# A change to a kernel

A Trainium2 kernel in Tile. Each change is traced through the code before it is run; then its result is given, and at the end why.

## The inputs

From the reference program:

~~~python
D_MODEL = 1024
BATCH = 1
SEQ = 256
DEPTH = 2
N_MEM = 256
D_FF = 2816
EPS = 1e-6
GLA_HEADS = 4
GLA_DK = D_MODEL // 2 // GLA_HEADS
GLA_DV = D_MODEL // GLA_HEADS
GLA_GATE_RANK = 16
GLA_GATE_TAU = 16.0
GLA_CHUNK = 64
MLA_HEADS = 8
MLA_Q_RANK = 384
MLA_KV_RANK = 256
MLA_NOPE = 128
MLA_ROPE = 64
MLA_DV = 128
ROPE_BASE = 10000.0
Q_BLOCK = 128
MEM_HEADS = 4
MEM_DH = 128
MEM_Q_WIDTH = MEM_HEADS * MEM_DH
MIX_WIDTH = D_MODEL + MEM_Q_WIDTH
GLA_WIDTHS = (GLA_HEADS * GLA_DK, GLA_HEADS * GLA_DK, GLA_HEADS * GLA_DV,
              GLA_GATE_RANK, GLA_HEADS * GLA_DV, MEM_Q_WIDTH)
GLA_IN = sum(GLA_WIDTHS)
GLA_SPLITS = tuple(int(c) for c in np.cumsum(GLA_WIDTHS)[:-1])
MLA_WIDTHS = (MLA_Q_RANK, MLA_KV_RANK, MLA_ROPE, MEM_Q_WIDTH)
MLA_IN = sum(MLA_WIDTHS)
MLA_SPLITS = tuple(int(c) for c in np.cumsum(MLA_WIDTHS)[:-1])
N_GLA = (DEPTH + 1) // 2
N_MLA = DEPTH // 2
DEPTH_2 = 1
D_MIX = D_MODEL
D_LRU = D_MIX // 2
LRU_HEADS = 8
CONV_WIDTH = 4
LRU_C = 8.0
def setup_inputs(seed=0):
    out = dict(first_inputs(seed))
    for name, value in second_inputs(seed + 1).items():
        if name != "x":
            out[name + "_2"] = value
    return out
def setup_inputs(seed=0):
    import zlib
    import numpy as np
    out = dict(_drawn_inputs(seed))
    spreads = {}
    factors = {'ffn1_norm': 3.083,
     'ffn2_norm': 3.936,
     'mem_norm': 7.709,
     'memq_norm': 8.0,
     'memk_norm': 8.0,
     'gla_out_norm': 4.093,
     'mla_q_norm': 8.0,
     'mla_kv_norm': 8.0,
     'mla_qn_norm': 8.0,
     'mla_qr_norm': 8.0,
     'mla_kn_norm': 8.0,
     'mla_kr_norm': 8.0,
     'norm1_g_2': 4.01,
     'conv_b_2': 3.542,
     'lru_ba_f_2': 29.041,
     'lru_bx_f_2': 27.014,
     'lru_ba_b_2': 33.028,
     'lru_bx_b_2': 21.443,
     'norm2_g_2': 4.974,
     'normf_g_2': 22.856}
    for name, (base, spread) in spreads.items():
        noise = np.random.default_rng([zlib.crc32(name.encode()), seed]).standard_normal(out[name].shape)
        drawn = base * np.exp(spread * noise) if base else spread * noise
        out[name] = __import__('jax').numpy.asarray(drawn.astype(out[name].dtype))
    for name, factor in factors.items():
        out[name] = (out[name] * factor).astype(out[name].dtype)
    return out
~~~

## The kernel

This version passes the check below. Parts that the changes do not touch are left out, as marked.

~~~python
from collections import deque
from contextlib import ExitStack
import numpy as np
import concourse.bass as bass
import concourse.tile as tile
from concourse import mybir
F32 = mybir.dt.float32
F32R = mybir.dt.float32r
I32 = mybir.dt.int32
AF = mybir.ActivationFunctionType
OP = mybir.AluOpType
AX = mybir.AxisListType
P = 128
S = 256
D = 1024
KD = 8
# ... lines 17 to 64 left out
def _pack(I):
    A = {}
    A["xT"] = np.ascontiguousarray(I["x"][0].reshape(S, KD, P).transpose(2, 1, 0))
    A["memT"] = np.ascontiguousarray(I["mem"][0].reshape(S, KD, P).transpose(2, 1, 0))
# ... lines 69 to 77 left out
    A["g_qk"] = np.ascontiguousarray(
        _ws(g[:, :1024]).reshape(4, 2, P, KD, P).transpose(0, 2, 1, 3, 4)).reshape(4, P, 2048)
    A["g_v"] = _rows2(g[:, 1024:2048])
    low = np.zeros((P, KD, P), np.float32)
    low[:, :, :16] = g[:, 2048:2064].reshape(KD, P, 16).transpose(1, 0, 2)
    A["g_low"] = low.reshape(1, P, 1024)
    A["g_r"] = np.ascontiguousarray(
        _ws(g[:, 2064:3088]).reshape(4, 2, P, KD, P).transpose(0, 2, 1, 3, 4)).reshape(4, P, 2048)
# ... lines 86 to 95 left out
    A["w_in2"] = np.ascontiguousarray(
        _ws(I["w_in_2"]).reshape(6, 2, P, KD, P).transpose(0, 2, 1, 3, 4)).reshape(6, P, 2048)
# ... lines 98 to 106 left out
    A["e_gate"] = np.ascontiguousarray(I["w_gate_2"]).reshape(NE, KD, P, 2048)
    A["e_up"] = np.ascontiguousarray(I["w_up_2"]).reshape(NE, KD, P, 2048)
# ... lines 109 to 129 left out
    cst[:, o:o + w] = I["w_router_2"].reshape(KD, P, NE).transpose(1, 0, 2).reshape(P, P)
# ... lines 131 to 155 left out
        self.slot = None
# ... lines 157 to 164 left out
class Step:
    def __init__(self, act, dve, f, pe=0.0, need=(), key=None, lat=0.0, da=False, free=False):
        self.act, self.dve, self.f, self.pe, self.key, self.lat, self.da, self.free = act, dve, f, pe, key, lat, da, free
        self.need = (need,) if isinstance(need, str) else need
class Build:
# ... lines 170 to 177 left out
    def task(self, fn, pieces=(), units=(), **k):
        self.tasks.append(Task(fn, pieces, units, **k))
    def stream(self, *steps):
        self.streams.append([max(self.t_act, self.t_dve), deque(steps)])
    def mark(self, key):
        self.done[key] = max(self.t_act, self.t_dve)
    def account(self, act, dve, pe=0.0, ready=0.0, da=False, lat=0.0):
# ... lines 185 to 188 left out
        for eng, c in ((("t_dve", dve / 2), ("t_act", act), ("t_dve", dve / 2)) if da else (("t_act", act), ("t_dve", dve))):
# ... lines 190 to 193 left out
        return t + lat
# ... lines 195 to 198 left out
    def emit_step(self, st):
        x = st[1].popleft()
        st[0] = self.account(x.act, x.dve, x.pe, self.ready(st[0], x), x.da, x.lat)
        x.f()
        if x.key:
            self.done[x.key] = st[0]
    def ready(self, t, x):
        return max([0.0 if x.free else t] + [self.done[k] for k in x.need])
    def drip(self):
        go = True
        while go:
            go = False
            for st in self.streams:
# ... lines 212 to 215 left out
                t = self.t_pe if x.pe else self.t_dve if x.da or not x.act else self.t_act
# ... lines 217 to 224 left out
    def ensure(self, *keys):
        for key in keys:
            if key in self.done:
                continue
            for st in self.streams:
                if any(x.key == key for x in st[1]):
                    while key not in self.done:
                        self.ensure(*st[1][0].need)
                        self.emit_step(st)
                    break
            else:
                raise AssertionError(key)
    def flush(self):
        for st in self.streams:
            while st[1]:
                self.ensure(*st[1][0].need)
# ... lines 241 to 260 left out
    def split(self, p, free):
        nc = self.nc
        assert p.unit.tile is not None
        raw = p.unit.tile[:, p.off:p.off + p.w]
        t = self.split_p.tile([P, 2, 1024], F32R, name="ws", tag="ws", bufs=SPLIT_BUFS)
        p.H, p.L = t[:, 0, :p.w], t[:, 1, :p.w]
        nc.scalar.copy(p.H, raw)
        nc.vector.tensor_tensor(p.L, raw, p.H.bitcast(F32), op=OP.subtract)
# ... lines 269 to 311 left out
    def ws_task(self, pieces, fn, cur):
        def go():
            ps = self.ps().rearrange("p (a t) -> p a t", a=2)
            n = len(pieces)
            first = True
            xH, xL = cur["hH"], cur["hL"]
            for k in range(KD):
                for s, p in enumerate(pieces):
                    H = p.H.rearrange("p (k m) -> p k m", k=KD)
                    L = p.L.rearrange("p (k m) -> p k m", k=KD)
                    self.mm3(ps[:, s], H[:, k], L[:, k], xH[:, k], xL[:, k], first, k == KD - 1 and s == n - 1)
                    first = False
                if self.mid and k == self.mid[0][0]:
                    self.mid.popleft()[1]()
            if "bc" in cur:
                fn(ps)
                return
            if "wait" not in cur:
                cur["wait"] = []
                self.mid.append((4, lambda: self.norm_tok(cur)))
                self.mid.append((1, lambda: self.norm_bc(cur)))
            cur["wait"].append(lambda: fn(ps))
        self.task(go, pieces)
        return self.tasks[-1]
    def rows_tasks(self, pieces, kper, width, nblk, banks, cur, fn, at=None):
        st = {}
        nk = len(pieces) * kper
        nw = width // nblk
        for i, p in enumerate(pieces):
            def go(i=i, p=p):
                if i == 0:
                    st["b"] = {(m, n): banks(m, n) for m in range(2) for n in range(nblk)}
                H = p.H.rearrange("p (k n) -> p k n", k=kper)
                L = p.L.rearrange("p (k n) -> p k n", k=kper)
                xH, xL = cur["hH"], cur["hL"]
                for kk in range(kper):
                    k = i * kper + kk
                    for m in range(2):
                        ms = slice(m * P, (m + 1) * P)
                        for n in range(nblk):
# ... lines 352 to 354 left out
                            mm(o, xH[:, k, ms], H[:, kk, ns], start=(k == 0), stop=False)
                            mm(o, xH[:, k, ms], L[:, kk, ns], start=False, stop=False)
                            mm(o, xL[:, k, ms], H[:, kk, ns], start=False, stop=(k == nk - 1))
                if i == len(pieces) - 1:
                    fn(st["b"])
            self.task(go, [p])
# ... lines 361 to 365 left out
    def norm_bank(self, b, gname, hH, hL, st):
        nc, x = self.nc, self.x
        for c in (2 * b, 2 * b + 1):
            g = self.col(gname, c)
            nc.scalar.activation(hH[:, c], x[:, c], AF.Copy, scale=g)
            nc.vector.scalar_tensor_tensor(hL[:, c], x[:, c], g, hH[:, c].bitcast(F32), op0=OP.mult, op1=OP.subtract)
        self.sq_bank(b, st)
    def sq_bank(self, b, st):
        nc, x = self.nc, self.x
        sq = self.h_p.tile([P, 512], F32, name="sq", tag="sq", bufs=2)
# ... lines 376 to 378 left out
        else:
            if b == 1:
                st["acc"] = self.h_p.tile([P, 512], F32, name="sqa", tag="sqa", bufs=1)
# ... lines 382 to 417 left out
        nc.scalar.copy(bc, ps[:, :S])
        return bc
    def x_bank(self, b, y, factor):
        nc = self.nc
        xv = self.x[:, 2 * b:2 * b + 2].rearrange("p a t -> p (a t)")
        if factor == 1.0:
            nc.vector.tensor_tensor(xv, y, xv, op=OP.add)
        else:
            nc.vector.scalar_tensor_tensor(xv, y, factor, xv, op0=OP.mult, op1=OP.add)
    def new_h(self):
        hH = self.h_p.tile([P, KD, S], F32R, name="hH", tag="hH", bufs=1)
        hL = self.h_p.tile([P, KD, S], F32R, name="hL", tag="hL", bufs=1)
        return hH, hL
    def y_start(self):
        self.y = [self.ps(f"y{b}") for b in range(4)]
        self.y_first = True
    def y_chunk(self, p, aH, aL):
        if self.y_first:
            self.y_start()
        for d in range(KD):
            o = self.y[d // 2][:, (d % 2) * S:(d % 2 + 1) * S]
# ... lines 439 to 456 stand in the diff
        gu, dd = self.A[f"gu{w}{i}"], self.A[f"dd{w}{i}"]
        cur = self.cur
        GU = [self.halves(gu[f]) for f in range(NF)]
        DD = [p for j in range(NF // 2) for p in self.halves(dd[j])]
        a = {}
        def up(f):
            def evac(ps):
                t = self.t_p.tile([P, 2, S], F32, name="gu", tag="gu", bufs=3)
                nc.vector.tensor_tensor(t, ps, cur["bc"][:, None, :].to_broadcast([P, 2, S]), op=OP.mult)
                nc.scalar.activation(t[:, 0], t[:, 0], AF.Silu)
                nc.vector.tensor_tensor(t[:, 1], t[:, 0], t[:, 1], op=OP.mult)
                aH = self.t_p.tile([P, S], F32R, name="aH", tag="aH", bufs=5)
                aL = self.t_p.tile([P, S], F32R, name="aL", tag="aL", bufs=5)
                nc.scalar.copy(aH, t[:, 1])
                nc.vector.tensor_tensor(aL, t[:, 1], aH.bitcast(F32), op=OP.subtract)
                a[f] = (aH, aL)
                self.charge(0.6, 1.3)
            self.ws_task(GU[f], evac, cur)
        def down(f):
            self.task(lambda: self.y_chunk(DD[f], *a.pop(f)), [DD[f]])
        lag = 3
# ... lines 478 to 486 left out
    def tail(self, ch, factor, nxt):
        st = {}
        def go():
            if nxt is not None:
                st["hH"], st["hL"] = self.new_h()
            self.y_tail([(p, *f()) for p, f in ch], factor,
                        (lambda b: self.norm_bank(b, nxt, st["hH"], st["hL"], st)) if nxt is not None else (lambda b: None))
        self.task(go, [p for p, _ in ch])
        self.cur = st
# ... lines 496 to 511 left out
        mx = self.sm_p.tile([P, 8], F32, name="mx", tag="mx", bufs=4)
# ... lines 513 to 540 left out
    def mem_begin(self, i):
        nc = self.nc
        st = self.mem = {}
        mu = Unit(self.A["memT"].rearrange("p k t -> p (k t)"))
        def load():
            raw = mu.tile.rearrange("p (k t) -> p k t", k=KD)
            H = self.mem_p.tile([P, KD, S], F32R, name="mH", tag="mH", bufs=1)
            L = self.mem_p.tile([P, KD, S], F32R, name="mL", tag="mL", bufs=1)
            st["hH"], st["hL"] = H, L
            if i == 0:
                sq = self.t_p.tile([P, 2, 1024], F32, name="msq", tag="msq", bufs=1)
            def chunk(c):
                g = self.col(f"mem_norm{i}", c)
                nc.scalar.activation(H[:, c], raw[:, c], AF.Copy, scale=g)
                nc.vector.scalar_tensor_tensor(L[:, c], raw[:, c], g, H[:, c].bitcast(F32), op0=OP.mult, op1=OP.subtract)
# ... lines 556 to 563 left out
            steps = [Step(0.4, 0.4, lambda c=c: chunk(c), free=True) for c in range(KD)]
            if i == 0:
                steps += [Step(1.0, 0, lambda b=b: square(b)) for b in range(2)] + [Step(0, 0, add, lat=4), Step(0, 0.1, sums, 1.7)]
            self.stream(*steps, Step(0, 0, lambda: self.release(mu)))
        self.task(load, units=[mu], hold=True)
    def mem_kv(self, i, tk, tv, before, done, at=None):
        nc = self.nc
        pieces = [p for j in range(4) for p in self.halves(self.A[f"kv{i}"][j])]
        def evac(b):
            before()
            if tk == tv:
                t = self.h_p.tile([P, 2, 2, 512], F32, name="mkv", tag=tk, bufs=1)
# ... lines 576 to 586 left out
    def heads_T(self, rows, nh, gain, name, tag, owner, pool=None, need=(), T=None):
        nc = self.nc
        box = {}
        def pair(h0):
# ... lines 591 to 598 left out
            for h in (0, 1):
                for m in range(2):
                    nc.tensor.transpose(ps[:, h, m * P:(m + 1) * P], rows(m, h0 + h), self.ident)
# ... lines 602 to 636 left out
    def gla(self, nxt):
        nc, A = self.nc, self.A
        i, cur = 0, self.cur
# ... lines 640 to 650 left out
        self.task(begin)
# ... lines 652 to 667 left out
        self.ws_task(self.halves(A["g_qk"][0]), qk(0), cur)
        self.ws_task(self.halves(A["g_low"][0]), low, cur)
        for j in range(1, 4):
            self.ws_task(self.halves(A["g_qk"][j]), qk(j), cur)
# ... lines 672 to 710 left out
        def gates():
            lam_begin, lam_steps = self.log_lam()
            self.stream(
                Step(0.6, 0.6, lambda: z(0), 0.9, "low"),
                Step(0.6, 0.6, lambda: z(1), 0.9, free=True),
                Step(2.3, 0, lambda: (nc.scalar.activation(g["ab"], g["ab"], AF.Exp, scale=-1.0), lam_begin()), key="lam"),
# ... lines 717 to 719 left out
                Step(0, 1.1, diff, key="diff", lat=1.2))
            self.stream(
# ... lines 722 to 727 left out
                Step(0, 1.1, lambda: pk("3", nc.vector), key="3"),
                Step(0, 1.1, lambda: pq("4"), key="4", free=True))
            lam_steps[0].need = ("lam",)
            self.stream(*lam_steps)
            k3 = lambda h: Step(0.3, 0.35, lambda: k3s(h), 0.65, ("3", "12") if h == 0 else (), f"k3{h}", free=h > 0)
            self.stream(*[k3(h) for h in range(4)])
        self.task(gates)
        ms = [{} for _ in range(4)]
        ss = {}
        def v_done(b):
# ... lines 738 to 745 left out
            o = lambda h: Step(0.7, 0.6, lambda: outs(h), 1.4, ("4", f"st{h}"), key=f"out{h}", free=True)
            self.stream(sts(0), sts(1), o(0), sts(2), o(1), sts(3), o(2), o(3))
        self.rows_tasks([p for j in range(4) for p in self.halves(A["g_v"][j])], 1, 1024, 2,
                        lambda m, n: self.ps(f"y{2 * m + n}"), cur, v_done)
        def qm_done(b):
            self.ensure("12", "4")
# ... lines 752 to 759 left out
        def r_evac(j):
            def evac(ps):
                if j % 2 == 0:
                    self.ensure("k33")
# ... lines 764 to 767 left out
                if j == 3:
                    self.stream(
                        Step(2.3, 0, lambda: silu(0), lat=2.5),
                        Step(1.0, 0, lambda: silu(1), key="r", lat=3, free=True))
                    self.stream(Step(1.5, 0.2, o_root, 0, ("out0", "out1", "out2", "out3", "r"), key="oroot", lat=5))
            return evac
        for j in range(4):
            self.ws_task(self.halves(A["g_r"][j]), r_evac(j), cur)
        def kv_done():
            v = lambda m: self.mk[:, m].rearrange("p (h d) -> p h d", h=4)
            self.stream(*[Step(0.5, 0.6, lambda m=m: self.row_sums(v(m), 4, P, ss["k"][:, 4 * m:4 * m + 4]), key=f"ks{m}", free=m > 0) for m in range(2)])
            self.mem_heads(ss["k"], i, "gq")
            S = lambda h, need=(): Step(0.9, 1.4, lambda: self.mem_s(h, ms[h]), 0.9, need, f"s{h}", da=True, free=h > 0)
            X = lambda h: Step(0.55, 0, lambda: self.mem_x(h, ms[h]), 0.45, f"s{h}", f"x{h}", free=True)
            O = lambda h: Step(0.3, 0.35, lambda: self.mem_o(h, ms[h]), 0.9, f"x{h}", f"o{h}", free=True)
            self.stream(
                S(0, ("mkT2", "qmT2")), S(1), X(0), S(2), X(1), O(0), S(3), X(2), O(1), X(3), O(2), O(3))
        self.mem_kv(i, "gbc", "mv", lambda: self.ensure("out3", "qmT2"), kv_done,
                    {6: lambda: self.task(lambda: (oT(0), oT(1)))})
# ... lines 787 to 834 left out
        WO = [p for j in range(6) for p in self.halves(A[f"wo{i}"][j])]
# ... lines 836 to 841 left out
        def oT(h):
            self.ensure("oroot")
# ... lines 844 to 850 left out
            H, L = g["hl"][:, h % 2, 0], g["hl"][:, h % 2, 1]
            nc.vector.tensor_tensor(t, ps.rearrange("p c m t -> p c (m t)"), g["r", h // 2][:, 2 * (h % 2):2 * (h % 2) + 2], op=OP.mult)
            nc.scalar.copy(H, t)
            nc.vector.tensor_tensor(L, t, H.bitcast(F32), op=OP.subtract)
            for c in range(2):
                g["oT", 2 * h + c] = (H[:, c], L[:, c])
        for c in range(8):
            self.task(lambda c=c: self.y_chunk(WO[c], *g["oT", c]), [WO[c]])
            if c in (1, 3):
                self.task(lambda h=(c + 3) // 2: oT(h))
        def mem_y(h):
            self.ensure(f"o{h}")
            return ms[h]["o"]
        for h in range(2):
            self.task(lambda h=h: self.y_chunk(WO[8 + h], *mem_y(h)), [WO[8 + h]])
        self.tail([(WO[8 + h], lambda h=h: mem_y(h)) for h in (2, 3)], 1.0, nxt)
    def qm_heads(self, qm, ss, i, tq, **k):
        v = lambda m: qm[:, m].rearrange("p (h d) -> p h d", h=4)
        self.stream(*[Step(0.5, 0.6, lambda m=m: self.row_sums(v(m), 4, P, ss[:, 8 + 4 * m:12 + 4 * m]), key=f"qs{m}", free=m > 0) for m in range(2)])
        self.stream(*self.heads_T(lambda m, h: qm[:, m, h * P:(h + 1) * P], 4, f"memq{i}", "qmT", tq, self, **k))
    def mem_heads(self, ss, i, tk, **k):
# ... lines 872 to 878 left out
        self.stream(Step(0.3, 0.3, root, 0, ("ks0", "ks1", "qs0", "qs1"), key="sc", lat=2.2))
        self.stream(*self.heads_T(lambda m, h: self.mk[:, m, h * P:(h + 1) * P], 4, f"memk{i}", "mkT", tk, self, need="sc", **k))
    def mla(self, nxt):
        nc, A = self.nc, self.A
        i, cur = 1, self.cur
# ... lines 884 to 899 left out
        self.task(begin)
# ... lines 901 to 908 left out
        def kq_done(b):
# ... lines 910 to 935 left out
            self.stream(Step(0.3, 0.3, kr_sums), Step(0, 0, kr_rope, 0, "kroots", lat=3), Step(0.3, 0, kr_T, 0.25, key="krT"))
# ... lines 937 to 940 left out
        self.rows_tasks([p for j in range(4) for p in self.halves(A["m_kq"][j], 576)], 1, 576, 2,
                        lambda m, n: self.ps(f"y{2 * m + n}"), cur, kq_done,
                        {2: lambda: self.task(lambda: self.norm_tok(cur)), 4: lambda: self.task(lambda: self.norm_bc(cur))})
# ... lines 944 to 955 left out
        def c_norm(which):
            ps = self.ps()
            c0, c1, w, name = (0, 3, 384, "rq") if which == "q" else (3, 5, 256, "rk")
            for m in range(2):
                for c in range(c0, c1):
                    nc.tensor.matmul(ps[:, m:m + 1], g["csq"][:, c, m * P:(m + 1) * P], self.ones[:, 0:1],
                                     start=(m == 0 and c == c0), stop=(m == 1 and c == c1 - 1), skip_group_check=True)
            g[name] = self.rstd_from(ps[:, 0:2], 2, w, name)
        C = [self.halves(A["m_c"][j])[0] for j in range(5)]
        self.ws_task(C[3:5], c_evac(3, 2), cur)
        self.ws_task(C[0:2], c_evac(0, 2), cur)
        self.task(lambda: c_norm("k"))
        self.ws_task(C[2:3], c_evac(2, 1), cur)
        def low_rank(pieces, nk, c0, n, r, dst, done=None):
            def go():
                b = [self.ps() for _ in range(2)]
                mm = nc.tensor.matmul
                for k in range(nk):
                    p, o = pieces[k // 2], (k % 2) * 512
                    for m in range(2):
                        ms = slice(m * P, (m + 1) * P)
                        mm(b[m], g["cH"][c0 + k][:, ms], p.H[:, o:o + 512], start=(k == 0), stop=False)
                        mm(b[m], g["cH"][c0 + k][:, ms], p.L[:, o:o + 512], start=False, stop=False)
                        mm(b[m], g["cL"][c0 + k][:, ms], p.H[:, o:o + 512], start=False, stop=(k == nk - 1))
# ... lines 980 to 985 left out
            self.task(go, pieces)
        def rows(name, w):
            def get(n):
                if n == 0:
                    p, tag = (self.h_p, {"v": "hH", "kn": "hL"}[name]) if name in ("v", "kn") else (self.mx, name)
# ... lines 991 to 994 left out
        kn, qn, qr, vv = rows("kn", 1024), rows("qn", 1024), rows("qr", 512), rows("v", 1024)
# ... lines 996 to 1008 left out
        def k_done():
# ... lines 1010 to 1014 left out
            self.stream(*[Step(1.0, 1.2, lambda m=m: self.row_sums(qn3(m), 8, P, g["A"][:, 0, m]), 0, "qn", free=True) for m in range(2)],
                        *[Step(0.5, 0.6, lambda m=m: self.row_sums(qr3(m), 8, 64, g["B"][:, m]), 0, "qr", free=True) for m in range(2)],
                        Step(0.4, 0.5, q_roots),
                        Step(0, 0, lambda: (self.scale_rows(qr3(0), g["B"][:, 0], 8, 64, nc.gpsimd),
                                            rope(qr3(0), 8, g["rtq"], 0, nc.gpsimd)), lat=4.6, key="rope0"),
# ... lines 1020 to 1022 left out
            self.stream(*[Step(1.0, 1.2, lambda m=m: self.row_sums(kn3(m), 8, P, g["A"][:, 1, m]), free=m > 0) for m in range(2)],
                        Step(0.4, 0.3, k_roots, key="kroots"),
# ... lines 1025 to 1036 left out
        self.task(lambda: c_norm("q"))
        ukv(1, kn, 1, done=k_done)
        uq(0, qn, 0)
        def qn_done():
            self.mark("qn")
            rows = lambda o: lambda m, h: g["qn"][:, m, (o + h) * P:(o + h + 1) * P]
            self.stream(*self.heads_T(rows(0), 4, "qn", "qTa", None, g, need="qr", T=lambda: ta()[:, 0:4]))
            self.stream(*self.heads_T(rows(4), 4, "qn", "qTb", "qTb", g))
# ... lines 1045 to 1048 left out
        def kv_done():
            v = lambda m: self.mk[:, m].rearrange("p (h d) -> p h d", h=4)
            self.stream(*[Step(0.5, 0.6, lambda m=m: self.row_sums(v(m), 4, P, ss["k"][:, 4 * m:4 * m + 4], "pr"), key=f"ks{m}", free=m > 0) for m in range(2)])
# ... lines 1052 to 1081 left out
        WO = [p for j in range(6) for p in self.halves(A[f"wo{i}"][j])]
        fs = [(s_, x_, o_, h) for h in range(8)] + [(self.mem_s, self.mem_x, self.mem_o, h) for h in range(4)]
        sts = [{} for _ in range(12)]
        def att(t):
            def go():
                if t == 0:
                    self.ensure("kT6", "qTa2", "qrTa0", "qrTb0", "krT")
                if t in (3, 4, 5):
                    self.ensure(*{3: ("qTb2",), 4: ("sc",), 5: ("qmT2", "mkT2")}[t])
# ... lines 1091 to 1095 left out
            self.task(go)
        LAG = (0, 2, 3)
        self.mem_kv(i, "hL", "hL", lambda: self.ensure("kT6"), kv_done, {4: lambda: att(0), 5: lambda: att(1), 6: lambda: att(2)})
        for t in range(3, 15):
            att(t)
            c = t - 4
            if 0 <= c < 10:
                self.task(lambda c=c: self.y_chunk(WO[c], *sts[c]["o"]), [WO[c]])
        self.tail([(WO[c], lambda c=c: sts[c]["o"]) for c in (10, 11)], 1.0, nxt)
    def second_begin(self):
# ... lines 1106 to 1115 left out
        nc.gpsimd.tensor_tensor(self.wr, self.cst[:, o:o + P].rearrange("p (c e) -> p c e", c=KD),
                                self.cst[:, n:n + KD][:, :, None].to_broadcast([P, KD, NE]), op=OP.mult)
    def second(self):
        nc, A = self.nc, self.A
        cur, lw = self.cur, {}
# ... lines 1121 to 1123 left out
        def prep():
            lw.update(self.lw)
            g["up"] = t4("lup", 260)
# ... lines 1127 to 1134 left out
        self.task(prep)
        def bcm(n=2):
            return cur["bc"][:, None, :].to_broadcast([P, n, S])
        def conv(ch):
            u, c = g["up"][:, ch], g["c"][:, ch]
            nc.scalar.activation(c, u[:, 0:S], AF.Identity, scale=self.col("conv_w", ch), bias=self.col("conv_b", ch))
            for k in range(1, 4):
                nc.vector.scalar_tensor_tensor(c, u[:, k:k + S], self.col("conv_w", 4 * k + ch), c, op0=OP.mult, op1=OP.add)
        def gate(d, w, c2):
            dst, bn = (g["r" + d], "ba_") if w == "a" else (g["i" + d], "bx_")
            ps = self.ps().rearrange("p (a t) -> p a t", a=2)
            for s in range(2):
                ch = 2 * c2 + s
                nc.tensor.matmul(ps[:, s], lw[w + d][:, ch * P:(ch + 1) * P], g["c"][:, ch], start=True, stop=True)
            for s in range(2):
                ch = 2 * c2 + s
                nc.scalar.activation(dst[:, ch], ps[:, s], AF.Sigmoid, bias=self.col(bn + d, ch))
        def decay(d, c2, f):
            n0 = 0 if d == "f" else 4
            for ch in (2 * c2, 2 * c2 + 1):
                if f == "e":
                    nc.scalar.activation(g["a" + d][:, ch], g["r" + d][:, ch], AF.Exp, scale=self.ls[:, n0 + ch:n0 + ch + 1])
                else:
                    nc.scalar.activation(g["r" + d][:, ch], g["r" + d][:, ch], AF.Tanh, scale=self.nls[:, n0 + ch:n0 + ch + 1])
        f_ = lambda z: z.rearrange("p h t -> p (h t)")
        def m1(d):
            nc.gpsimd.tensor_tensor(g["i" + d], g["i" + d], g["c"], op=OP.mult)
        def m2(d):
            t = t4("lc")
            nc.scalar.activation(t, g["a" + d], AF.Square)
            nc.vector.scalar_tensor_tensor(f_(g["r" + d]), f_(t), 1.0, f_(g["r" + d]), op0=OP.add, op1=OP.mult)
        def m3(d):
            nc.scalar.activation(g["r" + d], g["r" + d], AF.Sqrt)
        def m4(d):
            nc.vector.tensor_tensor(g["i" + d], g["i" + d], g["r" + d], op=OP.mult)
        def scan(d, c2):
            h, a, b = g["r" + d], g["a" + d], g["i" + d]
            r = slice(None, None, 1 if d == "f" else -1)
            for ch in (2 * c2, 2 * c2 + 1):
# ... lines 1174 to 1185 stand in the diff
            nc.vector.tensor_tensor(L, t, H.bitcast(F32), op=OP.subtract)
            g["yT", ch] = (H, L)
        def u_evac(j):
            def evac(ps):
                nc.vector.tensor_tensor(g["up"][:, 2 * j:2 * j + 2, 2:2 + S], ps, bcm(), op=OP.mult)
                self.charge(0, 0.65)
                self.stream(*[Step(0.4, 1.0, lambda c=c: conv(c), key=f"c{c}", free=True) for c in (2 * j, 2 * j + 1)])
                if j == 1:
# ... lines 1194 to 1210 stand in the diff
            self.ws_task(W[j], u_evac(j), cur)
        def g_evac(j):
            def evac(ps):
                if j == 0:
                    g["gt"] = t4("lgt")
                nc.vector.tensor_tensor(g["gt"][:, 2 * j:2 * j + 2], ps, bcm(), op=OP.mult)
                self.charge(0, 0.65)
                if j == 1:
                    self.mark("gt")
            return evac
        def f_evac(j):
            def evac(ps):
                if j == 0:
                    self.ensure("c3")
                    g["fx"] = t4("lup", 260)
                js = slice(2 * j, 2 * j + 2)
                f = g["fx"][:, js, 0:S]
                nc.vector.tensor_tensor(f, ps, bcm(), op=OP.mult)
                self.charge(0, 0.65)
                def fold():
                    nc.vector.tensor_tensor(g["fo"][:, js, 0, 1:P], f[:, :, 1:P], f[:, :, S - 1:P:-1], op=OP.add)
# ... lines 1232 to 1243 stand in the diff
            ps = self.ps().rearrange("p (r k e) -> p r k e", r=2, k=2)
            for r in range(2):
                gr = 2 * j + r
                nc.tensor.matmul(ps[:, r, 0], g["fo"][:, gr, 0], lw["fd"][:, 0:P], start=(r == 0), stop=True, skip_group_check=True)
                nc.tensor.matmul(ps[:, r, 1], g["fz"][:, gr], lw["fd"][:, 0:P], start=False, stop=False, skip_group_check=True)
                nc.tensor.matmul(ps[:, r, 1], g["fo"][:, gr, 1], lw["fd"][:, P:S], start=False, stop=(r == 1), skip_group_check=True)
            t = self.mx.tile([P, 2, 2, P], F32, name="fab", tag="fab", bufs=2)
            nc.scalar.copy(t, ps)
            g["ab", j] = t
        def four2(gr):
# ... lines 1254 to 1260 stand in the diff
        WO = [p for j in range(4) for p in self.halves(A["wo2"][j])]
# ... lines 1262 to 1271 stand in the diff
        lam = self.cst[:, o:o + 8]
        e, s, s2, acc, mn = (self.lam[:, j] for j in range(5))
        self.ls, self.nls = self.lam[:, 5], self.lam[:, 6]
        def begin():
            nc.scalar.activation(e, lam, AF.Abs)
            nc.scalar.activation(e, e, AF.Exp, scale=-1.0)
        def quotient():
            nc.vector.tensor_scalar(s, e, 2.0, None, op0=OP.add)
            nc.vector.reciprocal(s, s)
            nc.vector.tensor_tensor(s, s, e, op=OP.mult)
            nc.vector.tensor_tensor(s2, s, s, op=OP.mult)
            nc.vector.memset(acc, 1.0 / 19.0)
        def series(*ks):
            for k in ks:
                nc.vector.tensor_tensor(acc, acc, s2, op=OP.mult)
                nc.vector.tensor_scalar(acc, acc, 1.0 / k, None, op0=OP.add)
        def end():
            nc.vector.tensor_tensor(acc, acc, s, op=OP.mult)
            nc.vector.tensor_scalar(mn, lam, 0.0, None, op0=OP.min)
            nc.vector.scalar_tensor_tensor(acc, acc, -2.0, mn, op0=OP.mult, op1=OP.add)
            nc.vector.tensor_scalar(self.ls, acc, 8.0, None, op0=OP.mult)
# ... lines 1293 to 1295 left out
    def route_bank(self, b):
        nc, x, st = self.nc, self.x, self.rt
        if b == 0:
            st["xH"] = self.h_p.tile([P, 2, D], F32R, name="xH", tag="hH", bufs=1)
            st["xL"] = self.h_p.tile([P, 2, D], F32R, name="xL", tag="hL", bufs=1)
# ... lines 1301 to 1311 left out
        for m in range(2):
            sq = self.h_p.tile([P, 512], F32, name="sq", tag="sq", bufs=2)
            nc.scalar.activation(sq[:, :S], pv[:, m], AF.Square, accum_out=st["ss"][:, m, b:b + 1])
        def rows():
            bs = slice(b * S, (b + 1) * S)
            nc.scalar.copy(st["xH"][:, :, bs], pv)
            nc.vector.tensor_tensor(st["xL"][:, :, bs], pv, st["xH"][:, :, bs].bitcast(F32), op=OP.subtract)
        if b < 3:
            rows()
        else:
            st["rows"] = rows
    def route(self):
        nc, st = self.nc, self.rt
        def go():
            T = lambda n, shape, dt=F32: self.m_p.tile(shape, dt, name=n, tag=n, bufs=1)
            tok, mx, junk = T("rtok", [P, 2]), T("rmx", [P, 8]), T("rj", [P, 1])
            lg = st["lg"][:, :2 * NE].rearrange("p (m e) -> p m e", m=2)
            nc.vector.tensor_reduce(tok, st["ss"], axis=AX.X, op=OP.add)
            nc.scalar.activation(tok, tok, AF.Sqrt, bias=self.eps[:, 0:1], scale=1.0 / D)
            nc.scalar.activation(junk, self.eps, AF.Exp)
            nc.vector.tensor_reduce(mx[:, 0:2], lg, axis=AX.X, op=OP.max)
            nc.vector.reciprocal(tok, tok)
            nc.vector.scalar_tensor_tensor(mx[:, 2:4], mx[:, 0:2], -1.0, tok, op0=OP.mult, op1=OP.mult)
            ex, af = T("rex", [P, 2, NE]), T("raf", [P, 2, NE])
# ... lines 1336 to 1344 stand in the diff
            wk, m8 = T("wk", [NE, S]), [T(f"m8{r}", [NE, 8]) for r in range(4)]
            cur = pa
            for r in range(4):
                nc.vector.max(m8[r], cur)
                nc.vector.match_replace(wk, m8[r], cur, -1.0)
                cur = wk
            sel, sl = T("sel", [NE, S]), T("sl", [NE, S])
            nc.vector.tensor_scalar(sel, wk, -0.5, None, op0=OP.is_lt)
            nc.vector.tensor_tensor_scan(sl, self.onesr[:NE], sel, 0.0, OP.mult, OP.add)
            nc.vector.tensor_tensor(sl, sl, sel, op=OP.mult)
            pr = self.ps()[:, :2 * NE].rearrange("p (m e) -> p m e", m=2)
            for m in range(2):
                nc.tensor.transpose(pr[:, m], sl[:, m * P:(m + 1) * P], self.ident[:NE, :NE])
            st["oh"] = oh = T("oh", [P, 2, NE, CAP], F32R)
            for h in range(2):
                hs = slice(8 * h, 8 * h + 8)
                for m in range(2):
                    nc.vector.tensor_tensor(oh[:, m, hs], self.iota[:, None, :].to_broadcast([P, 8, CAP]),
# ... lines 1363 to 1369 stand in the diff
            nc.gpsimd.tensor_copy(st["ta"][:, :, :, 1], af)
        self.task(go)
    def gather(self, c, h):
        nc, st = self.nc, self.rt
        ps = self.ps()[:, :S]
        n = 0
        for m in range(2):
            for t in (st["xH"], st["xL"]):
                nc.tensor.matmul(ps, t[:, m, c * P:(c + 1) * P], st["oh"][:, m, 8 * h:8 * h + 8].rearrange("p e s -> p (e s)"),
                                 start=(n == 0), stop=(n == 3))
                n += 1
        dst, gn = st["xin"][:, c, h * S:(h + 1) * S], self.col("norm2", c)
        if c % 2:
            nc.scalar.activation(dst, ps, AF.Copy, scale=gn)
        else:
            nc.vector.tensor_scalar(dst, ps, gn, None, op0=OP.mult)
    def experts(self):
        nc, A, st = self.nc, self.A, self.rt
        Y = {}
        def start():
            idr = self.m_p.tile([P, P], F32R, name="idr", tag="idr", bufs=1)
            nc.scalar.copy(idr, self.ident)
# ... lines 1392 to 1415 left out
        self.task(fin)
    def expert(self, e, Y):
        nc, A, st = self.nc, self.A, self.rt
        G = [Unit(A["e_gate"][e, k]) for k in range(KD)]
        U = [Unit(A["e_up"][e, k]) for k in range(KD)]
# ... lines 1421 to 1435 left out
        def gu(k, which):
            def go():
# ... lines 1438 to 1440 left out
                for j in range(4):
                    nc.tensor.matmul(b[which][j * 32:(j + 1) * 32], st["xin"][:, k, es], u.tile[:, j * 512:(j + 1) * 512],
                                     start=(k == 0), stop=(k == KD - 1))
            self.task(go, units=[(G if which == "g" else U)[k]])
# ... lines 1445 to 1450 left out
                nc.tensor.transpose(ps[:, c * P:(c + 1) * P], sg[:, c * P:(c + 1) * P], self.ident)
            b["aT"] = self.m_p.tile([P, 4, P], F32, name="eaT", tag="eaT", bufs=2)
            nc.vector.tensor_copy(b["aT"], ps.rearrange("p (c t) -> p c t", c=4))
        def down(c):
            def go():
                if c == 0:
                    b["d"] = [self.ps() for _ in range(2)]
                for n in range(2):
                    for j in range(4):
                        u = Dn[c][j // 2]
                        o = (j % 2) * D + n * 512
                        nc.tensor.matmul(b["d"][n][j * 32:(j + 1) * 32], b["aT"][:, c, j * 32:(j + 1) * 32], u.tile[:, o:o + 512],
                                         start=(c == 0), stop=(c == 3))
            self.task(go, units=Dn[c])
        def fin():
            eo = self.m_p.tile([P, 2, 512], F32, name="eo", tag="eo", bufs=1)
            nc.scalar.activation(eo[:, 0], b["d"][0], AF.Copy, scale=b["ta"][:, 1:2])
            nc.vector.tensor_scalar(eo[:, 1], b["d"][1], b["ta"][:, 1:2], None, op0=OP.mult)
            for n in range(2):
                for m in range(2):
                    nc.tensor.matmul(Y[m, n], b["cw"][:, m * P:(m + 1) * P], eo[:, n], start=False, stop=(e == NE - 1), skip_group_check=True)
# ... lines 1472 to 1483 stand in the diff
            down(c)
        self.task(fin)
    def emit(self):
        nc, tc, A = self.nc, self.tc, self.A
        with ExitStack() as es:
            pool = lambda name, **k: tc.tile_pool(name=name, bufs=1, **k)
            self.psum = es.enter_context(pool("psum", space=bass.MemoryType.PSUM))
            const = es.enter_context(pool("const"))
            self.sm_p = es.enter_context(pool("small"))
            raw = es.enter_context(pool("raw"))
            es.enter_context(tc.manual_schedule())
            self.x = const.tile([P, KD, S], F32, name="x")
            for b in range(4):
                nc.sync.dma_start(out=self.x[:, 2 * b:2 * b + 2], in_=A["xT"][:, 2 * b:2 * b + 2])
            def ld(name, shape, dt=F32, src=None, eng=None):
                t = const.tile(shape, dt, name="c_" + name)
                (eng or nc.gpsimd).dma_start(out=t, in_=A[name] if src is None else src)
                return t
            self.cst = ld("cst", [P, NCST], eng=nc.scalar)
            bcast = lambda n, w: bass.AP(tensor=A[n].tensor, offset=A[n].offset, ap=[[0, P], [1, w]])
            self.ones = const.tile([P, P], F32, name="ones")
            nc.vector.memset(self.ones, 1.0)
# ... lines 1506 to 1510 left out
            self.wr = const.tile([P, KD, NE], F32, name="wr")
# ... lines 1512 to 1533 left out
            open_("h_p", "hp", "right")
            st = {}
            self.cur = st
            def first():
                st["hH"], st["hL"] = self.new_h()
                for b in range(4):
                    self.norm_bank(b, "ffn1_norm0", st["hH"], st["hL"], st)
            self.task(first)
            self.task(consts)
            up = self.upto
            def inside(attr, name, f):
                self.task(lambda: (open_(attr, name), self.done.clear()))
                f()
                self.task(lambda: close_(attr))
            def layer(i, mixer):
                self.task(lambda: open_("mem_p", "mem"))
                inside("t_p", "tp", lambda: self.ffn(i, 1, f"mix_norm{i}", {6: lambda: self.mem_begin(i)}))
                inside("mx", "mix", lambda: mixer(f"ffn2_norm{i}"))
                self.task(lambda: close_("mem_p"))
# ... lines 1553 to 1566 left out
            def after_gather():
                self.free += [(self.h_p, "hH", 1), (self.h_p, "hL", 1)]
                self.pump()
            self.after_gather = after_gather
            phases = [
# ... lines 1572 to 1574 left out
                lambda: (self.task(ahead), inside("t_p", "tp", lambda: self.ffn(1, 2, "norm1"))),
                lambda: (inside("mx", "lru", self.second), self.task(moe), self.route()),
# ... lines 1577 to 1582 left out
            if up is not None:
                if True:
                    nc.sync.dma_start(out=self.out.rearrange("a s d -> (a s d)").rearrange("(p c t) -> p c t", p=P, c=KD), in_=self.x)
# ... lines 1586 to 1598 left out
~~~

## The check

Each version is built for the chip and then run in the instruction-level simulator with its race detector on. The run must end, and the outputs must be finite and agree with the reference within bounds. A version can fail by a data race, a semaphore race, a deadlock, NaN or inf, wrong values, a read of memory that it has not written, or a refusal by the build. The simulator fills memory that was never written with NaN and refuses most reads of bytes that still belong to an earlier tile. Tile gives a tile its slot at its first write; tiles of one tag take their slots in the order in which the code first writes them, while other ready work may be reordered; a deadlock over slots is found when the kernel is built.

## Change 1, to the kernel above

~~~diff
--- before.py
+++ after.py
@@ -439,18 +439,23 @@
             self.mm3(o, p.H[:, d * P:(d + 1) * P], p.L[:, d * P:(d + 1) * P], aH, aL,
                      self.y_first and d % 2 == 0, False)
         self.y_first = False
-    def y_tail(self, ch, factor, after):
+    def y_tail(self, ch, factor, after, between=False):
         for b in range(4):
             for d in (2 * b, 2 * b + 1):
                 o = self.y[b][:, (d % 2) * S:(d % 2 + 1) * S]
                 for n, (p, aH, aL) in enumerate(ch):
                     self.mm3(o, p.H[:, d * P:(d + 1) * P], p.L[:, d * P:(d + 1) * P], aH, aL,
                              False, d % 2 == 1 and n == len(ch) - 1)
-        self.x_bank(0, self.y[0], factor)
-        for b in range(4):
-            if b < 3:
+            if between:
+                self.x_bank(b, self.y[b], factor)
+                if b:
+                    after(b - 1)
+        if not between:
+            self.x_bank(0, self.y[0], factor)
+            for b in range(3):
                 self.x_bank(b + 1, self.y[b + 1], factor)
-            after(b)
+                after(b)
+        after(3)
         self.y_first = True
     def ffn(self, i, w, nxt, extra=()):
         nc = self.nc
@@ -1174,12 +1179,13 @@
                 nc.vector.tensor_tensor_scan(h[:, ch, r], a[:, ch, r], b[:, ch, r], 0.0, OP.mult, OP.add)
         def hsum():
             nc.vector.tensor_tensor(g["rf"], g["rf"], g["rb"], op=OP.add)
-        def y_pair(tag, j):
-            if j == 0:
-                g[tag] = self.h_p.tile([P, 4, 2, S], F32R, name="ly" + tag, tag=tag, bufs=1)
-            return g[tag][:, j, 0], g[tag][:, j, 1]
+        def y_pair(tags, j):
+            for t in tags:
+                if j == 0:
+                    g["y" + t] = self.mx.tile([P, 4, 260 if t == "lup" else S], F32R, name="y" + t, tag=t, bufs=1)
+            return [g["y" + t][:, j, 0:S] for t in tags]
         def merge(ch):
-            H, L = y_pair("hL", ch)
+            H, L = y_pair(("laf", "lab"), ch)
             t = g["gt"][:, ch]
             nc.vector.tensor_tensor(t, t, g["rf"][:, ch], op=OP.mult)
             nc.scalar.copy(H, t)
@@ -1194,17 +1200,17 @@
                     self.stream(
                         *[Step(0.8, 0, lambda w=w, c2=c2, d=d: gate(d, w, c2), 1.5, (f"c{2 * c2}", f"c{2 * c2 + 1}"), f"{w}{d}{c2}", free=True)
                           for c2 in range(2) for w in "xa" for d in "fb"],
-                        Step(2.3, 0, lambda: nc.scalar.activation(g["gt"], g["gt"], AF.Gelu_apprx_tanh), 0, "gt"),
                         *[Step(2.0 if (d, c2) == ("f", 0) else 0.8, 0, lambda c2=c2, d=d, f=f: decay(d, c2, f), key=f"{f}{d}", free=True)
                           for f in "et" for d in "fb" for c2 in range(2)],
                         Step(0.95, 1.1, lambda: m2("f"), 0, ("mf", "mb"), free=True),
                         Step(0.95, 1.1, lambda: m2("b")),
                         *[Step(2.2 if d == "f" else 0.95, 0, lambda d=d: m3(d), key="q" + d) for d in "fb"])
                     self.stream(*[Step(0, 0, lambda d=d: m1(d), 0, f"x{d}1", f"m{d}", lat=2.3) for d in "fb"])
+                    self.stream(Step(2.3, 0, lambda: nc.scalar.activation(g["gt"], g["gt"], AF.Gelu_apprx_tanh), 0, ("gt", "qb"), "gelu"))
                     self.stream(*[x for d in "fb" for x in [Step(0, 1.1, lambda d=d: m4(d), 0, "q" + d)] + [
                         Step(0, 1.1, lambda d=d, c2=c2: scan(d, c2)) for c2 in range(2)]],
                         Step(0, 1.1, hsum),
-                        *[Step(0.4, 0.7, lambda c=c: merge(c), 0, "f3" if c == 0 else (), f"y{c}", da=True, free=c > 0) for c in range(4)])
+                        *[Step(0.4, 0.7, lambda c=c: merge(c), 0, "gelu" if c == 0 else (), f"y{c}", da=True, free=c > 0) for c in range(4)])
             return evac
         W = [self.halves(A["w_in2"][j]) for j in range(6)]
         for j in range(2):
@@ -1232,12 +1238,10 @@
                     nc.vector.tensor_tensor(g["fo"][:, js, 1, 1:P], f[:, :, 1:P], f[:, :, S - 1:P:-1], op=OP.subtract)
                     nc.gpsimd.tensor_copy(g["fo"][:, js, 0, 0:1], f[:, :, 0:1])
                     nc.gpsimd.tensor_copy(g["fz"][:, js, 0:1], f[:, :, P:P + 1])
-                self.stream(Step(0, 0.7, fold, lat=0.3),
-                            Step(0.6, 0, lambda: four1(j), 2.4),
+                self.stream(Step(0, 0.7, fold, lat=0.3, key=f"fold{j}"),
+                            Step(0.6, 0, lambda: four1(j), 2.4, "fold1"),
                             *[Step(0.4, 0.4, lambda r=r: four2(2 * j + r), 0.9, key=f"f{2 * j + r}", free=r > 0) for r in range(2)])
             return evac
-        for j in range(2):
-            self.ws_task(W[2 + j], g_evac(j), cur)
         for j in range(2):
             self.ws_task(W[4 + j], f_evac(j), cur)
         def four1(j):
@@ -1254,7 +1258,7 @@
             ps = self.ps()[:, :S]
             for k in range(2):
                 nc.tensor.matmul(ps, g["ab", gr // 2][:, gr % 2, k], lw["ft"][:, k], start=(k == 0), stop=(k == 1))
-            H, L = y_pair("hH", gr)
+            H, L = y_pair(("lup", "lgt"), gr)
             nc.scalar.copy(H, ps)
             nc.vector.tensor_tensor(L, ps, H.bitcast(F32), op=OP.subtract)
             g["yT", 4 + gr] = (H, L)
@@ -1262,10 +1266,14 @@
         def y(c):
             self.ensure(f"f{c - 4}" if c > 3 else f"y{c}")
             return g["yT", c]
-        for c in (4, 5, 6, 7, 0, 1):
+        for c in (4, 5, 6, 7):
+            self.task(lambda c=c: self.y_chunk(WO[c], *y(c)), [WO[c]])
+        for j in range(2):
+            self.ws_task(W[2 + j], g_evac(j), cur)
+        for c in (0, 1):
             self.task(lambda c=c: self.y_chunk(WO[c], *y(c)), [WO[c]])
         self.rt = {}
-        self.task(lambda: self.y_tail([(WO[c], *y(c)) for c in (2, 3)], 1.0, self.route_bank), [WO[2], WO[3]])
+        self.task(lambda: self.y_tail([(WO[c], *y(c)) for c in (2, 3)], 1.0, self.route_bank, True), [WO[2], WO[3]])
     def log_lam(self):
         nc = self.nc
         o = CST["lam_f"][0]
@@ -1336,9 +1344,9 @@
             for m in range(2):
                 nc.scalar.activation(ex[:, m], lg[:, m], AF.Exp, bias=mx[:, 2 + m:3 + m], scale=tok[:, m:m + 1],
                                      accum_out=mx[:, 4 + m:5 + m])
-            st["rows"]()
             nc.vector.reciprocal(mx[:, 6:8], mx[:, 4:6])
             nc.vector.tensor_tensor(af, ex, mx[:, 6:8][:, :, None].to_broadcast([P, 2, NE]), op=OP.mult)
+            st["rows"]()
             pa = self.ps()[:NE, :S]
             for m in range(2):
                 nc.tensor.transpose(pa[:, m * P:(m + 1) * P], af[:, m], self.ident)
@@ -1363,7 +1371,7 @@
                                             pr[:, m, hs, None].to_broadcast([P, 8, CAP]), op=OP.is_equal)
                 if h == 0:
                     st["xin"] = T("xin", [P, KD, NE * CAP])
-                    for c in range(KD):
+                    for c in range(2):
                         self.gather(c, 0)
             st["ta"] = T("rta", [P, 2, NE, 2])
             nc.gpsimd.tensor_copy(st["ta"][:, :, :, 0], tok[:, :, None].to_broadcast([P, 2, NE]))
@@ -1472,12 +1480,15 @@
         for k in range(KD):
             gu(k, "g")
             gu(k, "u")
-            if e == 0:
+            if e == 0 and k + 2 < KD:
+                self.task(lambda k=k: self.gather(k + 2, 0))
+            if e == 1:
                 self.task(lambda k=k: self.gather(k, 1))
-            if k == 0:
+            if k == 4:
                 self.task(comb)
         if e == 0:
             self.task(st["start"])
+        if e == 1:
             self.task(self.after_gather)
         self.task(act)
         for c in range(4):
~~~

### Trace

1. Hunks in order.
 - `y_tail` gains `between`: `x_bank` and `after` interleave with the closing matmuls on banks y0 to y3.
 - `y_pair` moves from tags hH and hL in `h_p` to laf/lab (merge) and lup/lgt (`four2`) in `self.mx`, bufs=1.
 - Gelu leaves the decay stream for its own stream, needing `("gt", "qb")`; merge(0) needs "gelu" instead of "f3".
 - `four1` needs "fold1"; fold gets key `fold{j}`.
 - The `g_evac` tasks move from before `f_evac` to after y_chunk 4 to 7.
 - The second `y_tail` call passes True.
 - `st["rows"]()` moves two vector instructions later.
 - The route task gathers c=0,1 only. Gathers 2..7 of half 0 go into expert 0, half 1 into expert 1, `comb` to k==4, and `after_gather` to expert 1.

2. `y_tail` with between=True. Trip b=0 closes y0 and calls `x_bank(0)`. b=1 closes y1, then `x_bank(1)`, `after(0)`. b=3 does `x_bank(3)`, `after(2)`, then the final `after(3)`. Each y bank is read only after its own stop matmul. `route_bank(0)` creates xH in tag hH; the former owner is `cur["hH"]`, last read by the W[2] and W[3] matmuls, which are queued earlier. With between=False, x_bank 0, 1, after 0, 2, after 1, 3, after 2, after 3 equals the old order. Closed.

3. laf/lab. merge(0) first writes ylaf and ylab after both scans and `hsum` in the same stream. The printed readers of `g["a"+d]` are `m2` and `scan`, both emitted before it. The lines giving `g["af"]` its tag are left out. Merge reads `g["gt"]` and `g["rf"]`, neither being one of the new tiles.

4. lup/lgt in `four2(0)`. ylup needs the fx tile finished. fx is read by fold 0 and fold 1, and `four1(0)` now waits for "fold1", so both folds are emitted before ylup's first write. When f0 is ensured, `self.ensure(*st[1][0].need)` finds fold1 in the second stream. ylgt is the first printed lgt tile; y_chunk 4..7 read it, and `g["gt"] = t4("lgt")` comes in a later task. The order matches the slot order. The 260-wide shape equals that of fx, and F32R has the width of F32.

5. Gelu. "gt" is marked in `g_evac(1)`, whose task precedes `y(0)`. `ensure("y0")` then reaches merge(0), whose need "gelu" leads to "gt" and "qb", both available. No missing key.

6. What lies between `u_evac` and `f_evac` now? Before, two `g_evac` tasks stood there. Now the ws tasks run W[0], W[1], W[4]. Suspicion: does the code that recycles lup still find all four convs emitted?

7. By hand. Task W[0] has no "bc", so it sets `cur["wait"] = []`, appends `(4, norm_tok)` and `(1, norm_bc)` to `mid`, and stores `u_evac(0)`. Task W[1] runs `norm_tok` at k=4; the next entry wants k=1, already past, so `u_evac(1)` is also stored. Task W[4] runs `norm_bc` at its k=1. Its body is left out; "bc" must come from it, and the stored closures must run there or later. Their streams are therefore registered at that point at the earliest: `[c0, c1]` by `u_evac(0)` and `[c2, c3]` by `u_evac(1)`.

8. The same `go` then runs k=2..7, which only issues `mm3`, and because "bc" is in cur calls `f_evac(0)` directly. It executes `self.ensure("c3")`. `ensure` searches for the stream with `any(x.key == key for x in st[1])`, finds the second one, and emits c2 and c3. Their `need` is empty. Stream `[c0, c1]` is untouched. No printed line between registration and this point calls `drip`; the body of `charge` is left out, and `u_evac(0)` calls it before registering its stream.

9. Next comes `g["fx"] = t4("lup", 260)`, and `nc.vector.tensor_tensor(f, ps, bcm(), op=OP.mult)` is its first write. Tag lup's previous tile is `g["up"]`, from `prep`'s `t4("lup", 260)`. conv(0) and conv(1) still have to read `g["up"][:, 0]` and `[:, 1]`, on Scalar for the Identity and on Vector for the three taps.

10. Result of that order: the fx write on Vector needs the slot of up, whose release depends on every accessor, conv(0) and conv(1) among them. Those are emitted later, and their `scalar_tensor_tensor` instructions stand behind the fx write in Vector's queue, whose order `tc.manual_schedule()` keeps as written. The write waits for the conv and the conv waits behind the write. Before the change, two whole W[2], W[3] tasks separated the registration from this ensure, leaving room for c0 and c1 to be emitted; removing them removes the only cover, since "c3" never implied c0 or c1.

11. Expert hunks. `gather(2,0)` is queued after gu(0), and gu(2) reads `xin[:, 2]` later; `gather(7,0)` is queued after gu(5), before gu(7). Half 1 is complete within expert 1, ahead of experts 8 and up. `after_gather` is queued after the k=7 gather of expert 1, so xH and xL are released only after their last reader. `comb` still precedes `fin`.

12. `st["rows"]()` reads its transposed bank before `pa = self.ps()`, as before. The two vector instructions passed over touch only `mx`, `ex` and `af`.

13. Weighing. The deferred `u_evac` closures make c0 and c1 pending exactly when `f_evac(0)` reuses lup, and the printed ensure covers only c2 and c3. That slot cycle is met when the kernel is built. The remaining doubt is whether unseen code in `norm_bc` or `charge` emits pending steps early. The other moves close. The forecast is a slot deadlock.

Verdict before the run: it deadlocks (chance of passing: 30 in 100).

### Result

The version deadlocked.

~~~text
DeadlockException: Deadlock detected!
Tile raw1_12107 (needed by I-12108, InstDMACopy from kernel.py::254) is waiting for a slot of tag 'raw1' (without tag= or offset=, a tile's tag is its name) of pool 'raw' (bufs=1); all of that tag's slots are held by raw1_11560.
Tile lup_12102 (needed by I-12103, InstTensorTensor from kernel.py::1234) is waiting for a slot of tag 'lup' (without tag= or offset=, a tile's tag is its name) of pool 'lru' (bufs=1); all of that tag's slots are held by lup_11893.
If the tiles on a line above must be live at the same time, raise bufs= for their tag or give some of them another tag.
  line 1606, in kernel: with tile.TileContext(nc) as tc:
~~~

## Trying a fix

Steps 8 to 10 found this. `lup_12102`, needed by I-12103 at line 1234, is `g["fx"]`; `lup_11893` is `g["up"]`, still awaiting c0 and c1. The `raw1` wait likely follows. The repair must finish both conv streams before `t4("lup", 260)`.

~~~diff
--- before.py
+++ after.py
@@ -1228,5 +1228,5 @@
             def evac(ps):
                 if j == 0:
-                    self.ensure("c3")
+                    self.ensure("c1", "c3")
                     g["fx"] = t4("lup", 260)
                 js = slice(2 * j, 2 * j + 2)
~~~

Each conv stream runs in order, so c1 brings c0 and c3 brings c2: every printed reader of `g["up"]` is emitted before the first write of `g["fx"]`. Emission merely moves earlier and takes no new slot. The remaining risk is a later fault that the build never reached, in the reuse of lgt, laf or lab, or in the PSUM slots during the interleaved tail. The printed order there looks sound, so a pass is likely. Chance of passing: 84 in 100.

The patched version passed the check.

The pass confirms that the conv streams, once emitted before fx, remove the deadlock, and that no later fault fails this check; the patched version was not run on a chip. The patch cures the fault and keeps every hunk. It rules out only the order in which a conv of the first stream is emitted after the first write of fx, and that order is the fault itself. The try says that the streams must finish before `t4("lup", 260)`; before the first write of fx would do, since Tile gives the slot there. The cause's "still awaiting c0 and c1" goes further than the message, which names no conv; c1, the last step of its stream, must have been pending, c0 perhaps. The `raw1` reading is a guess.

## Why change 1 failed

The deciding rule comes from the code: `ensure` empties one stream up to its key and enters others only through the needs of the steps it emits, and the convs have none. Before the change, the `g_evac` tasks between W[1] and W[4] likely gave the first conv stream time to be emitted; "c3" never implied it.

On a chip. The build stops while the instructions are being ordered, so no program exists and nothing reaches a chip.

The trace in hindsight. The forecast was right, and steps 8 to 10 decided it. One detail of step 10 is false: by the reckoning of step 7, `norm_bc` ran before the change at k=1 of W[2], so the registration came no earlier than inside W[2]. Not two whole tasks W[2] and W[3], but at most the rest of W[2], W[3] and the matmuls of W[4] lay between it and the ensure. The conclusion of step 10 does not depend on it. Step 7 rests on the unseen body of `norm_bc`, and step 8 on the unseen `charge`, which `u_evac(1)` calls after the first conv stream is registered, and on the unseen `mm3`; the pass of the patched version, which adds only "c1", settles the doubt, since a conv of that stream must still have been pending. Step 3 rests on the unseen tag of `g["af"]`, and step 12 on the unseen definition of `pv`. The trace named no second fault, and the run of the patched version showed none.

To carry over. Under `tc.manual_schedule()`, before the first write of a tile that reuses a single slot, every step that reads the old tile on the engine of that write must have been emitted. `ensure` with one key empties only that key's stream up to the key, and what its steps need. So, to be sure of it, each stream that reads the old tile there should be reached up to its last reading step by a key, by a need or by code that surely emits it earlier; time that other tasks happen to give is no sure cover.
